# A change to a kernel

A Trainium2 kernel in raw Bass. Each change is traced through the code before it is run; then its result is given, and at the end why.

## The inputs

From the reference program:

~~~python
D_MODEL = 1024
BATCH = 1
SEQ = 512
DEPTH = 1
HEAD_DIM = 64
A_GROUPS = ((128, 1), (512, 4), (2048, 16))
A_HEADS = 4
B_Q_HEADS = 8
B_KV_HEADS = 2
B_GROUP = B_Q_HEADS // B_KV_HEADS
B_WINDOW = 128
C_HEADS = 4
X_HEADS = 4
MEM_LEN = 256
D_FF = -(-8 * D_MODEL // (3 * 256)) * 256
NUM_BUCKETS = 32
MAX_DISTANCE = 2048
BLOCK = 128
N_A_BIAS = len(A_GROUPS) * A_HEADS
N_BIAS_HEADS = N_A_BIAS + B_Q_HEADS
FGATE_BIAS = 3.0
NEG_INF = -1e30
LN_EPS = 1e-5
ALPHA = (2 * DEPTH) ** 0.25
BETA = (8 * DEPTH) ** -0.25
IN_SPLITS = (
    len(A_GROUPS) * A_HEADS * HEAD_DIM,
    len(A_GROUPS) * A_HEADS * HEAD_DIM,
    len(A_GROUPS) * A_HEADS * HEAD_DIM,
    B_Q_HEADS * HEAD_DIM,
    B_KV_HEADS * HEAD_DIM,
    B_KV_HEADS * HEAD_DIM,
    C_HEADS * HEAD_DIM,
    C_HEADS * HEAD_DIM,
    C_HEADS * HEAD_DIM,
    C_HEADS,
    3 * D_MODEL,
)
IN_WIDTH = sum(IN_SPLITS)
SPLIT_POINTS = [int(p) for p in np.cumsum(IN_SPLITS)[:-1]]
~~~

The reference program's inputs, by name, type and shape:

~~~text
x: float32 [1, 512, 1024]
mem: float32 [1, 256, 1024]
w_in: float32 [1, 1024, 6916]
b_in: float32 [1, 6916]
attn_sinks: float32 [1, 8]
w_branch_a: float32 [1, 256, 1024]
w_branch_b: float32 [1, 512, 1024]
w_branch_c: float32 [1, 256, 1024]
w_mix_out: float32 [1, 1024, 1024]
ln1_g: float32 [1, 1024]
ln1_b: float32 [1, 1024]
w_xq: float32 [1, 1024, 256]
w_xkv: float32 [1, 1024, 512]
w_xo: float32 [1, 256, 1024]
ln2_g: float32 [1, 1024]
ln2_b: float32 [1, 1024]
w_ffn_in: float32 [1, 1024, 5632]
w_ffn_out: float32 [1, 2816, 1024]
ln3_g: float32 [1, 1024]
ln3_b: float32 [1, 1024]
rel_bias: float32 [32, 20]
~~~

## The kernel

This version passes the check below. Parts that the changes do not touch are left out, as marked.

~~~python
from contextlib import ExitStack
import numpy as np
import concourse.bass as bass
from concourse import mybir
from concourse.alu_op_type import AluOpType as ALU
F32 = mybir.dt.float32
F32R = mybir.dt.float32r
BF16 = mybir.dt.bfloat16
ACT = mybir.ActivationFunctionType
P = 128
D = 1024
SEQ = 512
MEM = 256
DH = 64
KT = D // P
TT = SEQ // P
N_AH, N_G = 4, 3
N_BH, N_BKV, N_CH, N_XH = 8, 2, 4, 4
D_FF = 2816
N_BIAS = N_G * N_AH + N_BH
N_BUCKETS, MAX_DIST = 32, 2048
ALPHA = 2.0 ** 0.25
LN_EPS = 1e-5
SCALE = DH ** -0.5
MASK = -1e30
HUGE = 3e38
QA, KA, VA0 = 0, 768, 1536
QB, KB, VB0 = 2304, 2816, 2944
QC, KC, VC0 = 3072, 3328, 3584
GATES = 3844
IN_W = GATES + 3 * D
VBC_N = 128 + 256 + 4
SEG1, SEG4, SEG16 = 3 * P - 1, 2 * P - 1, 2 * P - 1
SEG_N = SEG1 + SEG4 + SEG16
PT_SLOTS = 4
TAB_A_AFTER, TAB_B_AFTER = 7, 9
SEG_CUT = 448
ROW_COPIES = 16
LINE_PAD = 112
PAD_LINE = 488
N_TAB_A = 3 * (P // ROW_COPIES)
N_TAB_ALL = N_TAB_A + P // ROW_COPIES
def t5_bucket(dist):
    exact = N_BUCKETS // 2
    safe = np.maximum(dist, exact).astype(np.float32)
    large = exact + (np.log(safe / exact) / np.log(MAX_DIST / exact) * (N_BUCKETS - exact)).astype(np.int32)
    return np.where(dist < exact, dist, np.minimum(large, N_BUCKETS - 1)).astype(np.int32)
def table_constants():
    d1 = 2 * P - 1 - np.arange(SEG1)
    d4 = P - 1 - np.arange(SEG4)
    dist = np.concatenate([d1, 4 * d4, 4 * d4])
    bucket = t5_bucket(np.maximum(dist, 0))
    one_hot = (np.arange(N_BUCKETS)[:, None] == bucket[None]).astype(np.float32)
    a1 = np.where((d1 >= 0) & (d1 <= 128), 0.0, MASK)
    b1 = np.where((d1 >= 0) & (d1 <= 127), 0.0, MASK)
    a4 = np.where(d4 >= 0, 0.0, MASK)
    a16 = np.where((d4 >= 0) & (d4 % 4 == 0), 0.0, MASK)
    heads = [np.concatenate([b1 if h >= N_G * N_AH else a1, a4, a16]) for h in range(N_BIAS)]
    return one_hot, np.stack(heads).astype(np.float32)
T_QA, T_KA, T_KC, T_QB, T_N = 0, 6, 12, 16, 22
T_KB, T_QC, T_MASK, T_RECIP, T_WIDE = T_KA, T_KA + 2, T_KC + 2, T_QA + 2, T_QA + 4
OUT_TILES = [0, 1, T_QB, T_QB + 1, T_QB + 2, T_QB + 3, T_QC, T_QC + 1]
N_OUT_AB = 5
PV0 = 0
PV12 = 2
PQA = 6
PVBC = 18
PQB = 22
PG = 31
PM = 63
PKX = 71
PVX = 73
PXQ = 75
PXO = 77
PF = 79
PO = PF + 2 * (D_FF // P)
P_END = PO + D_FF // P
N_PAIR = D // 256
FF_T = D_FF // P
FF_PAIR = FF_T // 2
FRONT = ([("piece", 18), ("scores", 0), ("piece", 19), ("scores", 1), ("piece", 20), ("scores", 2), ("piece", 21),
          ("scores", 3), ("piece", 22), ("piece", 23), ("piece", 24), ("forward", 0), ("piece", 25), ("piece", 26),
          ("piece", 27), ("back", 0), ("piece", 28), ("piece", 29), ("piece", 30)])
MIX_ORDER = [2, 3, 0, 1]
N_TAIL = 6
def band_at(t):
    return 0 if t == 0 else P + (t - 1) * 256
N_SELF = 12
N_GROUP_PAIRS = 22
C_AT = [0, 128, 384, 768]
C_SCORES_AT = [10, 12, 14, 16]
def band_groups(base):
    own = [base + band_at(t) + (P if t else 0) for t in range(TT)]
    prev = [None] + [base + band_at(t) for t in range(1, TT)]
    return [([own[0], prev[1], own[1], prev[2]], [(0, 0, 256, 0), (1, 256, 256, 128)]),
            ([own[2], prev[3], own[3]], [(2, 0, 256, 256), (3, 256, 128, 384)])]
def head_units(h):
    base = 2048 * h
    return ([("A0", h, 0, 0, 128, base), ("A0", h, 1, 128, 256, base + 128)],
            [("A0", h, 2, 0, 256, base + 384), ("A0", h, 3, 256, 256, base + 640)],
            [("A1", h, s, s * P, P, base + 896 + s * P) for s in range(TT)],
            [("A2", h, s, s * P, P, base + 1408 + s * P) for s in range(TT)])
# ... lines 103 to 105 left out
        base, pair, part = 2048 * h, h - h % 2, h % 2
# ... lines 107 to 139 left out
def make_cross_jobs():
    jobs = []
    for half in range(2):
        base = 2048 * half
        banks = [[("X", h, 2 * half + i, 256 * i, 256, base + 512 * h + 256 * i) for i in range(2)] for h in range(N_XH)]
        groups = [([base + 512 * h + x for x in (0, 256, P, 256 + P)], [(0, 0, 256, 0), (1, 256, 256, 0)],
                   "X", h, True, True) for h in range(N_XH)]
        jobs.append((banks, groups, sum(banks, [])))
    return jobs
def front_for_splitters():
    order, split = [], PVBC
    for i, (what, n) in enumerate(FRONT):
        nxt = n if what == "piece" else min(m for w, m in FRONT[i:] if w == "piece")
        if what in ("scores", "piece") and nxt + 1 > split:
            split = nxt + 1
            order.append(("split", split))
        order.append((what, n))
    return order
def side_work(jobs):
    side = [[] for _ in range(N_GROUP_PAIRS)]
    for j in range(4, N_SELF):
        first = 2 * j - 7 if j < 8 else C_SCORES_AT[j - 8]
        for b in range(len(jobs[j][0])):
            side[first + b // 2].append((j, b))
    return side
def build_layer(nc, A, out):
    JOBS = make_jobs() + make_cross_jobs()
    SIDE = side_work(JOBS)
    N_JOB = len(JOBS)
# ... lines 169 to 194 left out
            acc_end.append(None)
            acc_kind.append((kind, h, j))
        acc_of[n] = acc_open[key]
        if last:
            acc_end[acc_open[key]] = n
    N_ACC = len(acc_end)
    N_XACC = 2 * N_XH
    FIRST_X = N_ACC - N_XACC
    N_OUT = FIRST_X // 2
    out_begin = [min(n for n in acc_of if acc_of[n] == 2 * k) // 2 for k in range(N_OUT)]
    out_end = [max(acc_end[2 * k], acc_end[2 * k + 1]) // 2 for k in range(N_OUT)]
    xaccs_ended = {n: [m for m in range(FIRST_X, N_ACC) if acc_end[m] in (n, n + 1)] for n in range(0, len(group_list), 2)}
    def acc_bank(m):
        return 6 + (m if m >= FIRST_X else m // 2) % 2
    w_in = A["w_in"][0].rearrange("(k p) n -> p k n", p=P)
    w_mix = A["w_mix_out"][0].rearrange("(k p) n -> p k n", p=P)
    w_br = [A[f"w_branch_{x}"][0].rearrange("(k p) n -> p k n", p=P) for x in "abc"]
    w_xkv = A["w_xkv"][0].rearrange("(k p) n -> p k n", p=P)
    w_xq = A["w_xq"][0].rearrange("(k p) n -> p k n", p=P)
    w_xo = A["w_xo"][0].rearrange("(k p) n -> p k n", p=P)
    w_f1 = A["w_ffn_in"][0].rearrange("(k p) n -> p k n", p=P)
    w_f2 = A["w_ffn_out"][0].rearrange("(k p) n -> p k n", p=P)
    rows1 = nc.dram_tensor("rows1", (N_AH + N_BH, ROW_COPIES, SEG1), F32, kind="Internal")
    rows4 = nc.dram_tensor("rows4", (N_AH, ROW_COPIES, SEG4), F32, kind="Internal")
    rows16 = nc.dram_tensor("rows16", (N_AH, ROW_COPIES, SEG16), F32, kind="Internal")
    with ExitStack() as ctx:
        def sem(name):
            return ctx.enter_context(nc.semaphore(name))
        def sb(name, shape, dt=F32, stack=None):
            return (stack or ctx).enter_context(nc.sbuf_tensor(name, shape, dt))
        sb("pad_base", [P, 96])
        raw = [sb(f"raw{i}", [P, 2048]) for i in range(2)]
        w_hi = [sb(f"w_hi{i}", [P, 1024], F32R) for i in range(2)]
        w_lo = [sb(f"w_lo{i}", [P, 1024], F32R) for i in range(2)]
        xt_hi = sb("xt_hi", [P, KT, SEQ], F32R)
        xt_lo = sb("xt_lo", [P, KT, SEQ], F32R)
        ident = sb("ident", [P, P])
        spread = sb("spread", [P, 516], BF16)
        upper = sb("upper", [P, 256], BF16)
        bias_t = sb("bias_t", [P, 54])
        sink = sb("sink", [P, N_BH])
        neg_sink = sb("neg_sink", [P, N_BH])
        stat_a = sb("stat_a", [P, TT, N_G, 2, N_AH])
        stat_nat = sb("stat_nat", [P, TT, N_G, 2, N_AH])
        comb_min = sb("comb_min", [P, TT, N_AH])
        comb_e = sb("comb_e", [P, TT, N_G, N_AH])
        comb_z = sb("comb_z", [P, TT, N_G, N_AH])
        factor = sb("factor", [P, TT, N_G, N_AH])
        factor_s = sb("factor_s", [P, 2, TT, N_AH])
        nmax = sb("nmax", [P, 64])
        psum_ = sb("psum_", [P, 64])
        rsum = sb("rsum", [P, 64])
        esink = sb("esink", [P, N_BH * TT])
        fl = sb("fl", [P, 3, TT, N_CH])
        logf = sb("logf", [P, TT, N_CH])
        lparts = sb("lparts", [P, 3, TT * N_CH], BF16)
        cum = sb("cum", [P, TT, N_CH])
        cum3 = sb("cum3", [P, TT, 3, N_CH])
        cparts = sb("cparts", [P, TT, N_CH, 3], BF16)
        gates_t = sb("gates_t", [P, SEQ], BF16)
        pick = sb("pick", [P, 2, N_CH // 2], BF16)
        row_sum = sb("row_sum", [P, TT, 2])
        neg_mean = sb("neg_mean", [P, TT])
        sq_sum = sb("sq_sum", [P, TT])
        var = sb("var", [P, TT])
        rstd = sb("rstd", [P, TT])
        half = sb("half", [P, 1])
        sb("pad_line", [P, PAD_LINE])
        with ExitStack() as st:
            memt_hi = sb("memt_hi", [P, KT, MEM], F32R, st)
            memt_lo = sb("memt_lo", [P, KT, MEM], F32R, st)
        sa = sb("sa", [P, 2, 512])
        ht = sb("ht", [P, 512])
        sb("hold_mem", [P, 2 * KT * MEM - 3 * 512])
        with ExitStack() as st:
            qk = sb("qk", [P, T_N, SEQ], F32, st)
            va = sb("va", [P, TT, 768], F32, st)
            vbc = sb("vbc", [P, TT, VBC_N], F32, st)
            sb("pad_vbc", [P, LINE_PAD], F32, st)
            tab1 = sb("tab1", [P, N_AH + N_BH, 256], F32, st)
            tab4 = sb("tab4", [P, N_AH, P], F32, st)
            tab16 = sb("tab16", [P, N_AH, P], F32, st)
            prob = sb("prob", [P, 4, 2048], F32, st)
            pt = sb("pt", [P, PT_SLOTS, 512], F32, st)
        causal = qk[:, T_MASK, :]
        with ExitStack() as st:
            sb("hold_qk", [P, T_N * SEQ + TT * 768 + TT * VBC_N + LINE_PAD], F32, st)
            mem_nat = sb("mem_nat", [P, 2, D], F32, st)
            sb("hold_tab", [P, (N_AH + N_BH) * 256 - 2 * D + 2 * N_AH * P], F32, st)
            x_nat = sb("x_nat", [P, TT, D], F32, st)
            one_hot = sb("one_hot", [N_BUCKETS, SEG_N], F32, st)
            seg_mask = sb("seg_mask", [N_BIAS, SEG_N], F32, st)
            seg_row = sb("seg_row", [N_BIAS, SEG_N], F32, st)
            b_rows = sb("b_rows", [54, P], F32, st)
            rel = sb("rel", [N_BUCKETS, N_BIAS], F32, st)
            sb("hold_p", [P, 4 * 2048 - TT * D - 3 * SEG_N - P - N_BIAS], F32, st)
            bv = sb("bv", [P, 768 + VBC_N], F32, st)
            parts = sb("parts", [P, 3, TT * N_G * 2 * N_AH], BF16, st)
            rest = sb("rest", [P, TT * N_G * 2 * N_AH], F32, st)
            moved = sb("moved", [P, TT * 2 * 24], F32, st)
            shift = sb("shift", [P, 896], BF16, st)
        PAD_V = TT * (768 + VBC_N) - KT * SEQ + LINE_PAD
        with ExitStack() as keep:
            resid = sb("resid", [P, TT, D], F32, keep)
            gb = sb("gb", [P, 2, D], F32, keep)
            squares = sb("squares", [P, D], BF16, keep)
            with ExitStack() as st:
                sg = sb("sg", [P, 6, 512], F32, st)
                mt = sb("mt", [P, 3, 512], F32, st)
            with ExitStack() as st:
# ... lines 305 to 331 left out
        ps = ctx.enter_context(nc.psum_tensor("ps", [P, 8, 512], F32))
# ... lines 333 to 349 left out
        dve_step = sem("dve_step")
# ... lines 351 to 360 left out
        rows_done, y_done, mean_done, sq_done, rstd_done, norm_done, gb_in = (
            sem("rows_done"), sem("y_done"), sem("mean_done"), sem("sq_done"), sem("rstd_done"), sem("norm_done"), sem("gb_in"))
# ... lines 363 to 366 left out
        def stat_col(kind, h, t):
            if kind == "X":
                return 48 + 8 * (t // 2) + 2 * h + t % 2
            return {"B": 0, "C": 32}[kind] + h * TT + t
        POOL_SCALES = (1, 3)
        def prob_at(kind, at, cols):
            return (probx if kind == "X" else prob)[:, at // 2048, at % 2048:at % 2048 + cols]
        def scale_units(j):
            for kind, h, t, _, cols, at in JOBS[j][2]:
                if kind == "A0":
                    f = factor[:, t, 0, h:h + 1]
                elif kind in ("A1", "A2"):
                    f = factor_s[:, 0 if kind == "A1" else 1, t, h:h + 1]
                else:
                    n = stat_col(kind, h, t)
                    f = rsum[:, n:n + 1]
                yield prob_at(kind, at, cols), f
        def scaled_before(j):
            scaled = [k for k in range(N_JOB) if k < N_AH or k >= N_SELF]
            return sum(len(JOBS[k][2]) for k in scaled if k <= j and (k in POOL_SCALES) == (j in POOL_SCALES))
        def scaled_for(j, g):
            read = (3, 8, 8, 12)[g] if j < N_AH else 2 * (g + 1)
            after = len(JOBS[j][2]) - read
            return scaled_before(j) - after
        def exps_of(j):
            return units_before[(j | 1) + 1 if JOBS[j][1][0][2] == "C" else j + 1]
        RECIP_AT = [n + 1 for n in out_begin[N_AH:]]
        SUMS_AT = {j: 2 * j - 4 if j < 8 else C_SCORES_AT[j - 7] + 1 for j in [4, 5, 6, 7, 8, 10]}
        def score_bank(j, b):
            return b
        def acc_half(kind, h):
            i = (h + (kind in ("A1", "A2"))) % 2
            return slice(64 * i, 64 * i + 64)
        def pt_count(n):
            first_x = groups_before[N_SELF]
            if n >= first_x:
                return pt_act, (first_x + 1) // 2 + n - first_x + 1
            return (pt_act, pt_dve)[n % 2], n // 2 + 1
        def split_slot(p):
            for first, n, hi, lo in ((PM + 2, 4, x_hi, x_lo), (PKX, 2, k_hi, k_lo), (PXQ, 3, c_hi, c_lo), (PXO + 1, 1, k_hi, k_lo)):
                if first <= p < first + n:
                    return hi[:, p - first, :], lo[:, p - first, :]
            if PF + 2 <= p < PF + 4:
                return c_hi[:, PF + 3 - p, :], c_lo[:, PF + 3 - p, :]
            if PO + FF_T - N_TAIL <= p < PO + FF_T - 2:
                i = 2 * (p - (PO + FF_T - N_TAIL))
                return (x[:, i:i + 2, :].rearrange("p k c -> p (k c)") for x in (xt_hi, xt_lo))
            return w_hi[p % 2][:, :], w_lo[p % 2][:, :]
# ... lines 415 to 449 left out
        def is_tile_piece(p):
            return PQA <= p < PVBC or PQB <= p < PM or PKX <= p < PVX or PXQ <= p < PXO or PF <= p < PO
        def chunk_of(p):
            return p // 2 if p < PQB + 4 else (PQB + 4) // 2 if p == PQB + 4 else (p + 1) // 2
        def piece_place(p):
            c = chunk_of(p)
            first = 2 * c if p <= PQB + 4 else 2 * c - 1
            return p - first, c % 2
        def last_piece(c):
            return 2 * c + 1 if c < 13 else 2 * c
# ... lines 460 to 494 left out
        CG, CM, CF, CO = 16, 32, 40, 40 + 2 * FF_PAIR
# ... lines 496 to 501 left out
        G_ARR = [32, 64]
        block = ctx.enter_context(nc.Block())
        @block.sync
        def _(sp):
# ... lines 506 to 511 left out
            def load(c):
                if c >= 2:
                    sp.wait_ge(lo_done, last_piece(c - 2) + 1)
                for dst, src in chunk_loads(c):
                    sp.dma_start(dst, src).then_inc(raw_in[c % 2], 16)
# ... lines 517 to 525 left out
            def tables(tab, rows, h0, nh, width, cols):
                for a in range(0, P, ROW_COPIES):
                    src = bass.AP(rows, h0 * ROW_COPIES * width + P - 1 - a,
                                  [[width - 1, ROW_COPIES], [ROW_COPIES * width, nh], [1, cols]])
                    sp.dma_start(tab[a:a + ROW_COPIES, h0:h0 + nh, :], src).then_inc(table_in, 16)
# ... lines 531 to 552 left out
            for c in range(CM, CF):
                load(c)
                if c == CM:
# ... lines 556 to 558 left out
                    for i, w in enumerate(("ln1_g", "ln1_b")):
                        sp.dma_start(gb[:, i, :], A[w][0:1, :].to_broadcast([P, D])).then_inc(gb_in, 16)
            sp.wait_ge(norm_done, TT)
            for i, w in enumerate(("ln2_g", "ln2_b")):
                sp.dma_start(gb[:, i, :], A[w][0:1, :].to_broadcast([P, D])).then_inc(gb_in, 16)
            for i in range(FF_PAIR):
                for q in range(2):
                    sp.wait_ge(lo_done, i * 4 + (PF + 2 * q - 2))
                    n0 = i * 256 + q * D_FF
                    sp.dma_start(raw[q][:, :].rearrange("p (k c) -> p k c", k=KT),
                                 w_f1[:, :, n0:n0 + 256]).then_inc(raw_in[q], 16)
            sp.wait_ge(norm_done, 2 * TT)
            for i, w in enumerate(("ln3_g", "ln3_b")):
                sp.dma_start(gb[:, i, :], A[w][0:1, :].to_broadcast([P, D])).then_inc(gb_in, 16)
            for n in range(FF_PAIR):
                sp.wait_ge(lo_done, PO + 2 * n - 2)
                sp.dma_start(raw[n % 2][:, :].rearrange("p (k c) -> p k c", k=2),
                             w_f2[:, 2 * n:2 * n + 2, :]).then_inc(raw_in[n % 2], 16)
            for t in range(TT - 1):
                sp.wait_ge(norm_done, 2 * TT + t + 1)
                sp.dma_start(out[0, t * P:(t + 1) * P, :], resid[:, t, :]).then_inc(stored, 16)
            for c in range(2):
                sp.wait_ge(norm_done, 3 * TT + c)
                cols = slice(512 * c, 512 * c + 512)
                sp.dma_start(out[0, (TT - 1) * P:, cols], resid[:, TT - 1, cols]).then_inc(stored, 16)
            sp.wait_ge(stored, 16 * (TT + 1))
        @block.gpsimd
        def _(pool):
# ... lines 587 to 616 left out
            def scale_probs(j):
                for v, f in scale_units(j):
                    pool.tensor_scalar(v, v, f, None, ALU.mult).then_inc(prob_pool, 1)
            pool.wait_ge(factor_ready, 2)
            for j in POOL_SCALES:
                scale_probs(j)
            def widen(k):
                kind, h, _ = acc_kind[2 * k]
                c = stat_col(kind, h, 0)
                pool.wait_ge(rsum_ready, k - N_AH + 1)
                if k - 2 >= N_AH:
                    pool.wait_ge(recip_ps, k - 2 - N_AH + 1)
                pool.tensor_copy(qk[:, T_WIDE + k % 2, :].rearrange("p (t h d) -> p t h d", t=TT, h=2),
                                 rsum[:, c:c + 2 * TT].rearrange("p (h t) -> p t h", t=TT).unsqueeze(3).to_broadcast([P, TT, 2, DH])
                                 ).then_inc(recip_wide, 1)
# ... lines 632 to 646 left out
            for n in range(3 * TT):
                t = n % TT
                pool.wait_ge(var_done, n + 1)
                pool.tensor_tensor(rstd[:, t:t + 1], var[:, t:t + 1], half[:, 0:1], ALU.pow).then_inc(rstd_done, 1)
        @block.scalar
        def _(act):
            def split(p):
                c = chunk_of(p)
                if p == 0:
                    act.wait_ge(first_in, 16)
                else:
                    act.wait_ge(raw_in[c % 2], arrive_at[c])
                if p >= 2:
                    act.wait_ge(piece_done, slot_spent(p))
                src, hi, _ = raw_piece(p)
                act.copy(hi, src).then_inc(hi_done, 1)
            def turn_drain(n, count):
                t, hf = n // 2, n % 2
                act.wait_ge(turned, count + 1)
                act.copy(xt_hi[:, 4 * hf:4 * hf + 4, t * P:(t + 1) * P],
                         ps[:, 2 * t + hf, :].rearrange("p (k c) -> p k c", k=4)).then_inc(turn_hi, 1)
# ... lines 668 to 683 left out
            def pt_drain(n):
                if pt_count(n)[0] is pt_act:
                    j, g = group_list[n]
                    act.wait_ge(pt_ps, n + 1)
                    if n >= PT_SLOTS:
                        act.wait_ge(av_done, n - PT_SLOTS + 1)
                    w = P * len(JOBS[j][1][g][0])
                    dst = ptx if j >= N_SELF else pt
                    act.copy(dst[:, n % PT_SLOTS, 0:w], ps[:, 4 + n % 2, 0:w]).then_inc(pt_act, 1)
            def first_part(k):
                act.wait_ge(av_done, acc_end[2 * k] + 1)
                half_ = acc_half("A0", k)
                act.copy(qk[half_, k // 2, :], ps[half_, acc_bank(2 * k), :]).then_inc(acc_act, 1)
            def recip_copy(k):
                act.wait_ge(recip_ps, k - N_AH + 1)
                act.wait_ge(acc_dve, k - 1)
                act.copy(qk[:, T_RECIP + k % 2, :], ps[:, acc_bank(2 * k + 2), :]).then_inc(recip_out, 1)
            def cross_hi(m):
                _, h, j = acc_kind[m]
                half_ = slice(64 * (h % 2), 64 * (h % 2) + 64)
                act.wait_ge(av_done, acc_end[m] + 1)
                q0 = 256 * (j - N_SELF)
                act.copy(ox_hi[half_, h // 2, q0:q0 + 256], ps[half_, acc_bank(m), 0:256]).then_inc(acc_act, 1)
# ... lines 707 to 720 left out
            for what, n in front_for_splitters():
# ... lines 722 to 726 left out
                elif what == "piece":
                    if n == 22:
                        act.wait_ge(abs_ready, 1)
                        act.activation(fl[:, 1, :, :], fl[:, 0, :, :], ACT.Exp).then_inc(act_f, 1)
                        act.wait_ge(act_f, 1)
                        act.activation(fl[:, 2, :, :], fl[:, 1, :, :], ACT.Ln, bias=1.0).then_inc(act_f, 1)
                elif what == "forward":
                    act.wait_ge(diff_ready, 1)
                    act.activation(comb_e[:, :, :, :], comb_e[:, :, :, :], ACT.Exp).then_inc(comb_exp, 1)
            def out_hi(m):
                act.copy(o_hi[:, m, :], qk[:, OUT_TILES[m], :]).then_inc(o_hi_done, 1)
# ... lines 738 to 768 left out
            def gate_split(i, q, wrap):
                p = PG + q
                c = q // 2
                slot = c % 2
                base = arrive_at[CG - 2 + slot]
                within = {0: 16, 1: 16, 2: 32, 3: 64}[c]
                act.wait_ge(raw_in[slot], (i + wrap) * G_ARR[slot] + (base + within))
                act.wait_ge(piece_done, (i + wrap) * 8 + (p - 1))
                v = raw[slot][:, :].rearrange("p (k c) -> p k c", k=KT)[:, :, (q % 2) * P:(q % 2 + 1) * P]
                act.copy(w_hi[p % 2][:, :].rearrange("p (k c) -> p k c", k=KT), v).then_inc(hi_done, 1)
# ... lines 779 to 787 left out
            def square(n):
                t = n % TT
                act.wait_ge(mean_done, n + 1)
                act.activation(squares[:, :], resid[:, t, :], ACT.Square, bias=neg_mean[:, t:t + 1],
                               accum_out=sq_sum[:, t:t + 1]).then_inc(sq_done, 1)
                act.wait_ge(sq_done, n + 1)
                act.activation(var[:, t:t + 1], sq_sum[:, t:t + 1], ACT.Copy, scale=1.0 / D, bias=LN_EPS).then_inc(var_done, 1)
            def turn_tile(k, t):
                for hf in range(2):
                    turn_drain(2 * t + hf, 2 * TT * k + 2 * t + hf)
# ... lines 798 to 833 left out
            F_BASE = [arrive_at[CF - 2], arrive_at[CF - 1]]
            def ffn_split(i, q, wrap):
                p = PF + q
                slot = (q // 2) % 2
                act.wait_ge(raw_in[slot], (i + wrap) * 16 + (F_BASE[slot] + 16))
                act.wait_ge(piece_done, (i + wrap) * 4 + (p - 1))
                v = raw[slot][:, :].rearrange("p (k c) -> p k c", k=KT)[:, :, (q % 2) * P:(q % 2 + 1) * P]
                act.copy(w_hi[p % 2][:, :].rearrange("p (k c) -> p k c", k=KT), v).then_inc(hi_done, 1)
            def ffn_iteration(i, first=False, last=False):
                for q in range(4):
                    if last and q == 3:
                        split(PO)
                    elif not (first and q < 3):
                        ffn_split(i, (q + 1) % 4, (q + 1) // 4)
                    if q < 2:
                        act.wait_ge(piece_done, i * 4 + (PF + q + 1))
                        if not first:
                            act.wait_ge(h_done, i * 2)
                        act.activation(sa[:, q, :], ps[:, q, :], ACT.Silu).then_inc(silu_done, 1)
            ffn_iteration(0, first=True)
            with act.Fori(1, FF_PAIR - 1) as i:
# ... lines 855 to 861 left out
        def _(dve):
            chain = [0]
            def link(ins):
                chain[0] += 1
                ins.then_inc(dve_step, 1)
                dve.wait_ge(dve_step, chain[0])
            def f32(ap):
                return ap.bitcast(F32)
            def rest_of(p):
                dve.wait_ge(hi_done, p + 1)
                src, hi, lo = raw_piece(p)
                dve.tensor_tensor(lo, src, f32(hi), ALU.subtract).then_inc(lo_done, 1)
            def turn_drain(n, count):
                t, hf = n // 2, n % 2
                dve.wait_ge(turn_hi, count + 1)
                at = (slice(None), slice(4 * hf, 4 * hf + 4), slice(t * P, (t + 1) * P))
                dve.tensor_tensor(xt_lo[at], ps[:, 2 * t + hf, :].rearrange("p (k c) -> p k c", k=4),
                                  f32(xt_hi[at]), ALU.subtract).then_inc(turn_lo, 1)
            def split3(dst, src, tmp):
                link(dve.tensor_copy(dst[:, 0, :], src))
                link(dve.tensor_tensor(tmp, src, dst[:, 0, :], ALU.subtract))
                link(dve.tensor_copy(dst[:, 1, :], tmp))
                link(dve.tensor_tensor(tmp, tmp, dst[:, 1, :], ALU.subtract))
                return dve.tensor_copy(dst[:, 2, :], tmp)
            def strided(bank):
                return ps[:, bank, :].rearrange("p (i s) -> p s i", s=4)
            def drain_piece(p):
                if p == PV0 + 1:
                    dve.wait_ge(piece_done, p + 1)
                    for b in range(2):
                        dve.tensor_tensor(va[:, 2 * b:2 * b + 2, 0:256], ps[:, b, :].rearrange("p (t c) -> p t c", t=2),
                                          bv[:, 0:256].unsqueeze(1).broadcast_to([P, 2, 256]), ALU.add).then_inc(proj_out, 1)
                elif p == PV12 + 3:
                    dve.wait_ge(piece_done, p + 1)
                    for t in range(TT):
                        dve.tensor_tensor(va[:, t, 256:768], ps[:, 2 + t, :], bv[:, 256:768], ALU.add).then_inc(proj_out, 1)
                elif PQA <= p < PVBC:
                    n = p - PQA
                    dve.wait_ge(piece_done, p + 1)
                    bank = (6, 7, 0, 1)[n % 4]
                    if n < 6:
                        if n % 6 < 2:
                            dst, src = qk[:, n, :], ps[:, bank, :]
                        else:
                            dst, src = qk[:, n, :].rearrange("p (s i) -> p s i", s=4), strided(bank)
                        dve.tensor_scalar(dst, src, bias_t[:, n:n + 1], SCALE, ALU.add, ALU.mult).then_inc(proj_out, 1)
                    else:
                        dst, src = qk[:, T_KA + n - 6, :], ps[:, bank, :]
                        if n % 6 >= 2:
                            dst, src = dst.rearrange("p (s i) -> p s i", s=4), strided(bank)
                        dve.tensor_scalar(dst, src, bias_t[:, n:n + 1], None, ALU.add).then_inc(proj_out, 1)
                elif p == PVBC + 3:
                    dve.wait_ge(piece_done, p + 1)
                    for t in range(TT):
                        dve.tensor_tensor(vbc[:, t, :], ps[:, 4 + t, 0:VBC_N], bv[:, 768:768 + VBC_N], ALU.add).then_inc(proj_out, 1)
                    dve.wait_ge(proj_out, 18 + 4)
                    dve.scalar_tensor_tensor(out=fl[:, 0, :, :], in0=vbc[:, :, 384:388], scalar=-1.0,
                                             in1=vbc[:, :, 384:388], op0=ALU.mult, op1=ALU.min).then_inc(abs_ready, 1)
                elif PQB <= p < PG:
                    n = p - PQB
# ... lines 922 to 930 left out
                    elif n < 7:
                        tile, col = (T_QB + n, 18 + n) if n < 4 else (T_QC + n - 5, 24 + n - 5)
                        dve.tensor_scalar(qk[:, tile, :], ps[:, bank, :], bias_t[:, col:col + 1], SCALE,
                                          ALU.add, ALU.mult).then_inc(proj_out, 1)
                    else:
                        dve.tensor_scalar(qk[:, T_KC + n - 7, :], ps[:, bank, :], bias_t[:, 26 + n - 7:27 + n - 7], None,
                                          ALU.add).then_inc(proj_out, 1)
            def scores_out(j, banks=None):
                for b in banks or range(len(JOBS[j][0])):
# ... lines 940 to 962 left out
            def sums_out(j):
                kind = JOBS[j][1][0][2]
                h0 = JOBS[j][1][0][3]
                c = stat_col(kind, h0, 0)
                v = slice(c, c + 2 * TT)
                dve.wait_ge(exp_done, exps_of(j))
                if kind == "B":
                    dve.wait_ge(esink_done, h0 + 2)
                    link(dve.tensor_tensor(psum_[:, v], psum_[:, v], esink[:, v], ALU.add))
                dve.reciprocal(rsum[:, v], psum_[:, v]).then_inc(rsum_ready, 1)
            def scale_probs(j, part=slice(0, None)):
                for v, f in list(scale_units(j))[part]:
                    dve.tensor_scalar(v, v, f, None, ALU.mult).then_inc(prob_dve, 1)
            def pt_drain(n):
                if pt_count(n)[0] is pt_dve:
                    j, g = group_list[n]
                    dve.wait_ge(pt_ps, n + 1)
                    if n >= PT_SLOTS:
                        dve.wait_ge(av_done, n - PT_SLOTS + 1)
                    w = P * len(JOBS[j][1][g][0])
                    dst = ptx if j >= N_SELF else pt
                    dve.tensor_copy(dst[:, n % PT_SLOTS, 0:w], ps[:, 4 + n % 2, 0:w]).then_inc(pt_dve, 1)
            def cross_lo(m):
                _, h, j = acc_kind[m]
                half_ = slice(64 * (h % 2), 64 * (h % 2) + 64)
                dve.wait_ge(acc_act, N_AH + m - FIRST_X + 1)
                q0 = 256 * (j - N_SELF)
                cols = slice(q0, q0 + 256)
                dve.tensor_tensor(ox_lo[half_, h // 2, cols], ps[half_, acc_bank(m), 0:256], f32(ox_hi[half_, h // 2, cols]),
                                  ALU.subtract).then_inc(oxl_done, 1)
            def out_drain(k):
# ... lines 994 to 996 left out
                if kind == "A0":
# ... lines 998 to 1000 left out
                    dve.tensor_tensor(o, ps[acc_half("A1", h), bank, :].rearrange("p (s i) -> p i s", s=4), o,
                                      ALU.add).then_inc(acc_dve, 1)
                else:
                    dve.wait_ge(recip_out, k - N_AH + 1)
                    tile = {"B": T_QB, "C": T_QC}[kind] + h // 2
                    dve.tensor_tensor(qk[:, tile, :], ps[:, bank, :], qk[:, T_RECIP + k % 2, :], ALU.mult).then_inc(acc_dve, 1)
            for n in range(2 * TT):
                turn_drain(n, n)
                if n == 1:
                    rest_of(0)
            def small_tables():
                dve.wait_ge(seg_ps, 3)
                dve.tensor_copy(bias_t[:, :], ps[:, 6, 448:502]).then_inc(seg_ready, 1)
                dve.tensor_tensor(seg_row[:, 0:SEG_CUT], ps[0:N_BIAS, 7, 0:SEG_CUT], seg_mask[:, 0:SEG_CUT], ALU.add).then_inc(seg_ready, 1)
                dve.tensor_tensor(seg_row[:, SEG_CUT:SEG_N], ps[0:N_BIAS, 6, 0:SEG_N - SEG_CUT], seg_mask[:, SEG_CUT:SEG_N],
                                  ALU.add).then_inc(seg_ready, 1)
                link(dve.tensor_scalar(neg_sink[:, :], sink[:, :], -1.0, None, ALU.mult))
                dve.wait_ge(seg_ready, 1)
# ... lines 1019 to 1033 left out
            for what, n in front_for_splitters():
# ... lines 1035 to 1038 left out
                elif what == "piece":
# ... lines 1040 to 1043 left out
                    if n == 23:
# ... lines 1045 to 1049 left out
                        split3(lparts, logf[:, :, :].rearrange("p t h -> p (t h)"),
                               fl[:, 0, :, :].rearrange("p t h -> p (t h)")).then_inc(lparts_ready, 1)
                    if n == 23:
                        dve.wait_ge(exp_done, units_before[N_AH])
                        split3(parts, stat_a[:, :, :, :, :].rearrange("p t g d h -> p (t g d h)"), rest[:, :]).then_inc(parts_ready, 1)
                elif what == "forward":
                    dve.wait_ge(cum_ps, 1)
# ... lines 1057 to 1063 left out
                    link(dve.tensor_tensor(left, left, cparts[:, :, :, 1], ALU.subtract))
                    dve.tensor_copy(cparts[:, :, :, 2], left).then_inc(cum_ready, 1)
                    dve.wait_ge(moved_ps, 1)
                    link(dve.tensor_copy(moved[:, :], ps[:, 0, 0:192]))
# ... lines 1068 to 1075 left out
                    dve.tensor_tensor(comb_e[:, :, :, :], comb_min[:, :, :].unsqueeze(2).broadcast_to([P, TT, N_G, N_AH]),
                                      stat_nat[:, :, :, 0, :], ALU.subtract).then_inc(diff_ready, 1)
                    dve.wait_ge(comb_exp, 1)
                    link(dve.tensor_tensor(comb_z[:, :, :, :], comb_e[:, :, :, :], stat_nat[:, :, :, 1, :], ALU.mult))
# ... lines 1080 to 1087 left out
                elif what == "back":
                    dve.wait_ge(cumt_ps, 1)
                    dve.wait_ge(const_ready, 6)
                    for at in (0, 64):
                        dve.tensor_copy(gates_t[at:at + 3 * N_CH, :], ps[at:at + 3 * N_CH, 3, :]).then_inc(cumt_out, 1)
                    dve.wait_ge(back_ps, 1)
                    link(dve.tensor_copy(moved[:, 0:96], ps[:, 2, 0:96]))
                    msw = moved[:, 0:96].rearrange("p (g s c h) -> p g s c h", g=2, s=TT, c=3)
                    for g in range(2):
                        link(dve.tensor_tensor(factor_s[:, g, :, :], msw[:, g, :, 0, :], msw[:, g, :, 1, :], ALU.add))
                        dve.tensor_tensor(factor_s[:, g, :, :], factor_s[:, g, :, :], msw[:, g, :, 2, :], ALU.add).then_inc(factor_ready, 1)
            def out_lo(m):
                dve.wait_ge(o_hi_done, m - N_OUT_AB + 1)
                dve.tensor_tensor(o_lo[:, m, :], qk[:, OUT_TILES[m], :], f32(o_hi[:, m, :]), ALU.subtract).then_inc(o_lo_done, 1)
# ... lines 1102 to 1120 left out
            def gate_rest(i, q, wrap):
                p = PG + q
                slot = (q // 2) % 2
                dve.wait_ge(hi_done, (i + wrap) * 8 + (p + 1))
                v = raw[slot][:, :].rearrange("p (k c) -> p k c", k=KT)[:, :, (q % 2) * P:(q % 2 + 1) * P]
                s = p % 2
                dve.tensor_tensor(w_lo[s][:, :].rearrange("p (k c) -> p k c", k=KT), v,
                                  f32(w_hi[s][:, :]).rearrange("p (k c) -> p k c", k=KT), ALU.subtract).then_inc(lo_done, 1)
            MERGE_STEPS = 6
            def gate_iteration(i, last):
                for q in range(8):
                    if 0 < q < 7:
                        gate_rest(i, q + 1, 0)
                    if q >= 6:
# ... lines 1135 to 1142 left out
                        if not (isinstance(i, int) and step(0) == 0):
                            dve.wait_ge(merge_step, step(0))
                        dve.tensor_tensor(mt[:, 0, :], ps[:, banks[0], :], sg[:, b, :], ALU.mult).then_inc(merge_step, 1)
                        dve.tensor_tensor(mt[:, 1, :], ps[:, banks[1], :], sg[:, 2 + b, :], ALU.mult).then_inc(merge_step, 1)
                        if last:
                            rest_of(PM + b)
                        else:
                            gate_rest(i, b, 1)
                        dve.tensor_tensor(mt[:, 2, :], ps[:, banks[2], :], sg[:, 4 + b, :], ALU.mult).then_inc(
                            merged_even if b == 0 else merged_odd, 1)
                        dve.wait_ge(merge_step, step(2))
                        dve.tensor_tensor(mt[:, 0, :], mt[:, 0, :], mt[:, 1, :], ALU.add).then_inc(merge_step, 1)
                        dve.wait_ge(merge_step, step(3))
                        dve.wait_ge(merged_even if b == 0 else merged_odd, i + 1)
                        dve.tensor_tensor(mt[:, 0, :], mt[:, 0, :], mt[:, 2, :], ALU.add).then_inc(merge_step, 1)
                        dve.wait_ge(merge_step, step(4))
                        dve.tensor_copy(mh, mt[:, 0, :]).then_inc(merge_step, 1)
                        dve.wait_ge(merge_step, step(5))
                        dve.tensor_tensor(ml, mt[:, 0, :], f32(mh), ALU.subtract).then_inc(merge_step, 1)
            gate_iteration(0, False)
            with dve.Fori(1, N_PAIR - 1) as i:
                gate_iteration(i, False)
            gate_iteration(N_PAIR - 1, True)
            def norm_sums(n):
                t = n % TT
                if n == 0:
                    dve.wait_ge(resid_in, 16)
                for c in range(2):
                    if (t, c) == (TT - 1, 1):
                        dve.wait_ge(piece_done, (PM + KT, PXO + 2, P_END)[n // TT])
                    else:
                        dve.wait_ge(rows_done, (2 * TT - 1) * (n // TT) + 2 * t + c + 1)
                    v = resid[:, t, c * 512:(c + 1) * 512]
                    dve.scalar_tensor_tensor(out=v, in0=v, scalar=ALPHA, in1=ps[:, 2 * t + c, :], op0=ALU.mult, op1=ALU.add,
                                             accum_out=row_sum[:, t, c:c + 1]).then_inc(y_done, 1)
                dve.wait_ge(y_done, 2 * n + 2)
                dve.tensor_scalar(neg_mean[:, t:t + 1], row_sum[:, t, 0:1], row_sum[:, t, 1:2], -1.0 / D, ALU.add,
                                  ALU.mult).then_inc(mean_done, 1)
            def norm_last(n):
                t = n % TT
                link(dve.scalar_tensor_tensor(out=sa[:, :, :].rearrange("p a c -> p (a c)"), in0=resid[:, t, :],
                                              scalar=neg_mean[:, t:t + 1], in1=gb[:, 0, :], op0=ALU.add, op1=ALU.mult))
                dve.wait_ge(sq_done, n + 1)
                dve.wait_ge(rstd_done, n + 1)
                for c in range(2):
                    cols = slice(512 * c, 512 * c + 512)
                    dve.scalar_tensor_tensor(out=resid[:, t, cols], in0=sa[:, c, :], scalar=rstd[:, t:t + 1], in1=gb[:, 1, cols],
                                             op0=ALU.mult, op1=ALU.add).then_inc(norm_done, 1)
            def norm_out(n):
                t = n % TT
                v = resid[:, t, :]
                if t == 0:
                    dve.wait_ge(gb_in, 32 * (n // TT + 1))
                dve.wait_ge(sq_done, n + 1)
                link(dve.scalar_tensor_tensor(out=v, in0=v, scalar=neg_mean[:, t:t + 1], in1=gb[:, 0, :], op0=ALU.add, op1=ALU.mult))
                dve.wait_ge(rstd_done, n + 1)
                dve.scalar_tensor_tensor(out=v, in0=v, scalar=rstd[:, t:t + 1], in1=gb[:, 1, :], op0=ALU.mult,
                                         op1=ALU.add).then_inc(norm_done, 1)
            def turn_tile(k, t):
                for hf in range(2):
                    turn_drain(2 * t + hf, 2 * TT * k + 2 * t + hf)
            for p in range(PM + 2, PKX + 2):
                rest_of(p)
            norm_sums(0)
            norm_out(0)
            norm_sums(1)
            norm_out(1)
            turn_tile(1, 0)
            norm_sums(2)
            norm_out(2)
            turn_tile(1, 1)
            norm_sums(3)
            norm_out(3)
            rest_of(PVX)
            turn_tile(1, 2)
            rest_of(PVX + 1)
            dve.memset(zero[:, :], 0.0).then_inc(zero_ready, 1)
            for n in range(2):
                dve.wait_ge(piece_done, PKX + n + 1)
                dve.tensor_copy(kx[:, n, :], ps[:, n, 0:MEM]).then_inc(memkv_out, 1)
                rest_of(PXQ + n)
            dve.wait_ge(piece_done, PVX + 2)
            dve.tensor_copy(vx[:, :, :], ps[:, 2, :].rearrange("p (m c) -> p m c", m=2)).then_inc(memkv_out, 1)
            rest_of(PXO)
            rest_of(PXO + 1)
            def queries_out(half_t):
                for n in range(2):
                    if half_t == 0:
                        dve.wait_ge(xq_ps, n + 1)
                    else:
                        dve.wait_ge(piece_done, PXQ + n + 1)
                    dve.tensor_scalar(qx[:, n, 256 * half_t:256 * half_t + 256], ps[:, 4 + 2 * half_t + n, 0:256], SCALE, None,
                                      ALU.mult).then_inc(xq_out, 1)
            def head_scaled(j, h):
                c = stat_col("X", h, 2 * (j - N_SELF))
                dve.wait_ge(exp_done, units_before[j] + 2 * (h + 1))
                dve.reciprocal(rsum[:, c:c + 2], psum_[:, c:c + 2]).then_inc(rsum_ready, 1)
                dve.wait_ge(rsum_ready, N_OUT - N_AH + N_XH * (j - N_SELF) + h + 1)
                scale_probs(j, slice(2 * h, 2 * h + 2))
# ... lines 1242 to 1279 left out
            def ffn_rest(i, q, wrap):
                p = PF + q
                slot, s = (q // 2) % 2, p % 2
                dve.wait_ge(hi_done, (i + wrap) * 4 + (p + 1))
                v = raw[slot][:, :].rearrange("p (k c) -> p k c", k=KT)[:, :, (q % 2) * P:(q % 2 + 1) * P]
                dve.tensor_tensor(w_lo[s][:, :].rearrange("p (k c) -> p k c", k=KT), v,
                                  f32(w_hi[s][:, :]).rearrange("p (k c) -> p k c", k=KT), ALU.subtract).then_inc(lo_done, 1)
            def ffn_iteration(i, first=False, last=False):
                for q in range(4):
# ... lines 1289 to 1292 left out
                    if q >= 2:
# ... lines 1294 to 1299 left out
                        if not (first and b == 0):
                            dve.wait_ge(ffn_step, i * 4 + 2 * b)
                            dve.wait_ge(h_done, i * 2 + b)
                        dve.tensor_tensor(ht[:, :], ps[:, 2 + b, :], sa[:, b, :], ALU.mult).then_inc(ffn_step, 1)
                        dve.wait_ge(ffn_step, i * 4 + (2 * b + 1))
                        dve.tensor_copy(hh, ht[:, :]).then_inc(ffn_step, 1)
# ... lines 1306 to 1313 left out
            for t in range(TT):
# ... lines 1315 to 1317 left out
                else:
                    dve.wait_ge(mean_done, 3 * TT)
                    norm_last(2 * TT + t)
        @block.tensor
        def _(pe):
            def mm3(dst, a_hi, a_lo, b_hi, b_lo, start, stop):
                pe.matmul(dst, a_hi, b_hi, start=start, stop=False)
                pe.matmul(dst, a_lo, b_hi, start=False, stop=False)
                return pe.matmul(dst, a_hi, b_lo, start=False, stop=stop)
            def tile_piece(p, bank, a_hi=xt_hi, a_lo=xt_lo, cols=slice(0, SEQ), at=0, signal=True):
                wh, wl = (w.rearrange("p (k c) -> p k c", k=KT) for w in split_slot(p))
                n = cols.stop - cols.start
                for k in range(KT):
                    ins = mm3(ps[:, bank, at:at + n], wh[:, k, :], wl[:, k, :], a_hi[:, k, cols], a_lo[:, k, cols],
                              k == 0, k == KT - 1)
                if signal:
                    ins.then_inc(piece_done, 1)
                return ins
            def natural(x, k, t):
                return x[:, k, t * P:(t + 1) * P]
            def residue(x, k, s):
                return x[:, k, s:s + 4 * (P - 1) + 1:4]
            def v_piece(p, k0, nk, cols, place, pick, x_hi=xt_hi, x_lo=xt_lo, tiles=TT):
                s = p % 2
                wh, wl = (w[s][:, 0:nk * cols].rearrange("p (k c) -> p k c", k=nk) for w in (w_hi, w_lo))
                for kk in range(nk):
                    k = k0 + kk
                    for t in range(tiles):
                        bank, c0, first, last = place(t)
                        ins = mm3(ps[:, bank, c0:c0 + cols], pick(x_hi, k, t), pick(x_lo, k, t), wh[:, kk, :], wl[:, kk, :],
                                  k == 0, k == KT - 1)
                ins.then_inc(piece_done, 1)
            def turn(src, t, bank):
                for hf in range(2):
                    for k in range(4):
                        ins = pe.transpose(ps[:, bank + hf, k * P:(k + 1) * P], src[:, t, (4 * hf + k) * P:(4 * hf + k + 1) * P],
                                           ident[:, :])
                    yield ins
            pe.wait_ge(const_ready, 1)
            def piece_zero(t):
                pe.wait_ge(turn_lo, 2 * t + 2)
                return v_piece_two(pe, 0, w_hi, w_lo, xt_hi, xt_lo, ps, 0, (t,), lambda t: (t // 2, 256 * (t % 2)), mm3, natural)
            def turn_x(t):
                pe.wait_ge(x_in[t], 16)
                for ins in turn(x_nat, t, 2 * t):
                    ins.then_inc(turned, 1)
            def keep_warm(n):
                for _ in range(n):
                    pe.matmul(ps[:, 7, 0:P], ident[:, :], ident[:, :], start=True, stop=True)
# ... lines 1367 to 1418 left out
            def key_gates(h, n):
                half_ = slice(64 * (h % 2), 64 * (h % 2) + 64)
                return pick[half_, h % 2, h // 2:h // 2 + 1].to_broadcast([64, P]), gates_t[half_, 0:n]
# ... lines 1422 to 1443 left out
            def v_tile(kind, h, kb):
                if kind == "A0":
                    return va[:, kb, h * DH:(h + 1) * DH]
                if kind in ("A1", "A2"):
                    g = int(kind[1])
                    return va[:, kb, 256 * g + h * DH:256 * g + (h + 1) * DH]
                if kind == "B":
                    return vbc[:, kb, (h // 4) * DH:(h // 4 + 1) * DH]
                if kind == "C":
                    return vbc[:, kb, 128 + h * DH:128 + (h + 1) * DH]
                return vx[:, kb, h * DH:(h + 1) * DH]
# ... lines 1455 to 1467 left out
            def turn_recip(k):
                pe.wait_ge(recip_wide, k - N_AH + 1)
                pe.wait_ge(acc_dve, k)
                for t in range(TT):
                    cols = slice(t * P, (t + 1) * P)
                    ins = pe.transpose(ps[:, acc_bank(2 * k + 2), cols], qk[:, T_WIDE + k % 2, cols], ident[:, :])
                ins.then_inc(recip_ps, 1)
# ... lines 1475 to 1601 left out
            def rows_part(p, k, t, n, a_hi, a_lo, start, stop):
                w_h, w_l = split_slot(p)
                cols = slice(n * 512, (n + 1) * 512)
                rows = slice(t * P, (t + 1) * P)
                return mm3(ps[:, 2 * t + n, :], a_hi[:, k, rows], a_lo[:, k, rows], w_h[:, cols], w_l[:, cols], start, stop)
# ... lines 1607 to 1625 left out
            def turn_tile(k, t):
                pe.wait_ge(norm_done, TT * (k - 1) + t + 1)
                pe.wait_ge(y_done, 2 * (TT * (k - 1) + t + 1))
                for ins in turn(resid, t, 2 * t):
                    ins.then_inc(turned, 1)
# ... lines 1631 to 1660 left out
            def queries(half_t):
                for n in range(2):
                    pe.wait_ge(lo_done, PXQ + n + 1)
                    ins = tile_piece(PXQ + n, 4 + 2 * half_t + n, cols=slice(256 * half_t, 256 * half_t + 256), signal=False)
                    ins.then_inc(xq_ps if half_t == 0 else piece_done, 1)
# ... lines 1666 to 1702 left out
            def ffn_piece(i, q):
                p = PF + q
                pe.wait_ge(lo_done, i * 4 + (p + 1))
                wh, wl = (w[p % 2][:, :].rearrange("p (k c) -> p k c", k=KT) for w in (w_hi, w_lo))
                for k in range(KT):
                    ins = mm3(ps[:, q, :], wh[:, k, :], wl[:, k, :], xt_hi[:, k, :], xt_lo[:, k, :], k == 0, k == KT - 1)
                ins.then_inc(piece_done, 1)
# ... lines 1710 to 1740 left out
_INS = ["x", "mem", "w_in", "b_in", "attn_sinks", "w_branch_a", "w_branch_b", "w_branch_c", "w_mix_out", "ln1_g", "ln1_b",
        "w_xq", "w_xkv", "w_xo", "ln2_g", "ln2_b", "w_ffn_in", "w_ffn_out", "ln3_g", "ln3_b", "rel_bias"]
def kernel(**inputs):
    import concourse.bacc as _bacc
    from concourse.bass_utils import run_bass_kernel_spmd as _run
    nc = _bacc.Bacc("TRN2", target_bir_lowering=False, num_devices=1)
    arrays = {f"in_{name}": np.ascontiguousarray(inputs[name]) for name in _INS}
    arrays["in_one_hot"], arrays["in_seg_mask"] = table_constants()
    aps = {name[3:]: nc.dram_tensor(name, a.shape, mybir.dt.from_np(a.dtype), kind="ExternalInput").ap()
           for name, a in arrays.items()}
    out = nc.dram_tensor("out", (1, SEQ, D), F32, kind="ExternalOutput").ap()
    build_layer(nc, aps, out)
    r = _run(nc, [arrays], core_ids=[0])
    return r.results[0]["out"]
~~~

## The check

Each version is built for the chip and then run in the instruction-level simulator with its race detector on. The run must end, and the outputs must be finite and agree with the reference within bounds. A version can fail by a data race, a semaphore race, a deadlock, NaN or inf, wrong values, a read of memory that it has not written, or a refusal by the build. The simulator fills memory that was never written with NaN and refuses most reads of bytes that still belong to an earlier tile.

## Change 1, to the kernel above

~~~diff
--- before.py
+++ after.py
@@ -38,6 +38,7 @@
 ROW_COPIES = 16
 LINE_PAD = 112
 PAD_LINE = 488
+HOLD_SMALL = 320
 N_TAB_A = 3 * (P // ROW_COPIES)
 N_TAB_ALL = N_TAB_A + P // ROW_COPIES
 def t5_bucket(dist):
@@ -234,32 +235,35 @@
         bias_t = sb("bias_t", [P, 54])
         sink = sb("sink", [P, N_BH])
         neg_sink = sb("neg_sink", [P, N_BH])
-        stat_a = sb("stat_a", [P, TT, N_G, 2, N_AH])
-        stat_nat = sb("stat_nat", [P, TT, N_G, 2, N_AH])
-        comb_min = sb("comb_min", [P, TT, N_AH])
-        comb_e = sb("comb_e", [P, TT, N_G, N_AH])
-        comb_z = sb("comb_z", [P, TT, N_G, N_AH])
-        factor = sb("factor", [P, TT, N_G, N_AH])
-        factor_s = sb("factor_s", [P, 2, TT, N_AH])
         nmax = sb("nmax", [P, 64])
         psum_ = sb("psum_", [P, 64])
         rsum = sb("rsum", [P, 64])
-        esink = sb("esink", [P, N_BH * TT])
-        fl = sb("fl", [P, 3, TT, N_CH])
-        logf = sb("logf", [P, TT, N_CH])
-        lparts = sb("lparts", [P, 3, TT * N_CH], BF16)
-        cum = sb("cum", [P, TT, N_CH])
-        cum3 = sb("cum3", [P, TT, 3, N_CH])
-        cparts = sb("cparts", [P, TT, N_CH, 3], BF16)
-        gates_t = sb("gates_t", [P, SEQ], BF16)
-        pick = sb("pick", [P, 2, N_CH // 2], BF16)
         row_sum = sb("row_sum", [P, TT, 2])
         neg_mean = sb("neg_mean", [P, TT])
         sq_sum = sb("sq_sum", [P, TT])
         var = sb("var", [P, TT])
         rstd = sb("rstd", [P, TT])
         half = sb("half", [P, 1])
-        sb("pad_line", [P, PAD_LINE])
+        with ExitStack() as st:
+            stat_a = sb("stat_a", [P, TT, N_G, 2, N_AH], F32, st)
+            stat_nat = sb("stat_nat", [P, TT, N_G, 2, N_AH], F32, st)
+            comb_min = sb("comb_min", [P, TT, N_AH], F32, st)
+            comb_e = sb("comb_e", [P, TT, N_G, N_AH], F32, st)
+            comb_z = sb("comb_z", [P, TT, N_G, N_AH], F32, st)
+            factor = sb("factor", [P, TT, N_G, N_AH], F32, st)
+            factor_s = sb("factor_s", [P, 2, TT, N_AH], F32, st)
+            esink = sb("esink", [P, N_BH * TT], F32, st)
+            fl = sb("fl", [P, 3, TT, N_CH], F32, st)
+            logf = sb("logf", [P, TT, N_CH], F32, st)
+            lparts = sb("lparts", [P, 3, TT * N_CH], BF16, st)
+            cum = sb("cum", [P, TT, N_CH], F32, st)
+            cum3 = sb("cum3", [P, TT, 3, N_CH], F32, st)
+            cparts = sb("cparts", [P, TT, N_CH, 3], BF16, st)
+            gates_t = sb("gates_t", [P, SEQ], BF16, st)
+            pick = sb("pick", [P, 2, N_CH // 2], BF16, st)
+            sb("pad_line", [P, PAD_LINE], F32, st)
+        norm_part = sb("norm_part", [P, D])
+        sb("hold_small", [P, HOLD_SMALL])
         with ExitStack() as st:
             memt_hi = sb("memt_hi", [P, KT, MEM], F32R, st)
             memt_lo = sb("memt_lo", [P, KT, MEM], F32R, st)
@@ -1193,10 +1197,14 @@
                 v = resid[:, t, :]
                 if t == 0:
                     dve.wait_ge(gb_in, 32 * (n // TT + 1))
+                dve.wait_ge(mean_done, n + 1)
+                if n:
+                    dve.wait_ge(norm_done, n)
+                link(dve.scalar_tensor_tensor(out=norm_part[:, :], in0=v, scalar=neg_mean[:, t:t + 1], in1=gb[:, 0, :], op0=ALU.add,
+                                              op1=ALU.mult))
                 dve.wait_ge(sq_done, n + 1)
-                link(dve.scalar_tensor_tensor(out=v, in0=v, scalar=neg_mean[:, t:t + 1], in1=gb[:, 0, :], op0=ALU.add, op1=ALU.mult))
                 dve.wait_ge(rstd_done, n + 1)
-                dve.scalar_tensor_tensor(out=v, in0=v, scalar=rstd[:, t:t + 1], in1=gb[:, 1, :], op0=ALU.mult,
+                dve.scalar_tensor_tensor(out=v, in0=norm_part[:, :], scalar=rstd[:, t:t + 1], in1=gb[:, 1, :], op0=ALU.mult,
                                          op1=ALU.add).then_inc(norm_done, 1)
             def turn_tile(k, t):
                 for hf in range(2):
~~~

### Trace

1. The diff, hunk by hunk.
 - Constant `HOLD_SMALL = 320`.
 - Allocation: sixteen small tensors (`stat_a` through `pick`) and `pad_line` move below `half` into an inner `ExitStack`. When it closes, `norm_part` [P, 1024] F32 and `hold_small` [P, 320] take their place. `nmax`, `psum_`, `rsum`, `row_sum`, `neg_mean`, `sq_sum`, `var`, `rstd` and `half` stay permanent.
 - `norm_out`: new waits `mean_done >= n + 1` and, for n > 0, `norm_done >= n`. The first pass writes `norm_part` instead of `v` and moves above the `sq_done` wait. The second pass reads `norm_part` and writes `v`.

2. Is the replaced region as large as its replacement? In bytes per partition: `stat_a` 384, `stat_nat` 384, `comb_min` 64, `comb_e`, `comb_z` and `factor` 192 each, `factor_s` 128, `esink` 128, `fl` 192, `logf` 64, `lparts` 96, `cum` 64, `cum3` 192, `cparts` 96, `gates_t` 1024, `pick` 8. That is 3400, and `pad_line` adds 1952 for 5352. If each tensor is rounded to 32 bytes, `pick` takes 32 and the sum is 5376. The new pair is 4096 + 1280 = 5376. Growth is 0 with such rounding and 24 bytes without. In neither case do later tensors start inside the old small tensors.

3. Does the total still fit? With 32-byte rounding: `pad_base` 384, `raw` 16384, `w_hi` and `w_lo` 16384, `xt` 32768, `ident` 512, `spread` 1056, `upper` 512, `bias_t` 224, the sinks 64 give 68288. The three 64-column tensors add 768, and the six statistics with `half` add 192, giving 69248. The region of step 2 makes 74624 and the `memt`/`hold_mem` region of 16384 makes 91008. The attention stack is 45056 + 12288 + 6208 + 448 + 12288 + 2048 + 2048 + 32768 + 8192 = 121344. The peak of this stack is 212352. The Trainium skill's SBUF page gives about 208 KiB usable, so roughly 500 bytes are left. The other overlays have left-out members, but their growth is the same 0 or 24 bytes. Space closes.

4. Which live data does `norm_part` cover? It covers bytes 0 to 4096 of the region: every moved small tensor and the start of `pad_line`. Its first write is in `norm_out(0)`. So all readers and writers of the small tensors must be finished by then, and none may come later.

5. PE readers: `key_gates` reads `pick` and `gates_t` for kind C scores; the cumulative and statistics matmuls use `lparts`, `cparts` and similar, in partly unseen lines. `norm_sums(0)` precedes `norm_out(0)` and waits `rows_done >= 1`, raised by PE for the mix projection. That projection uses the branch outputs, so it follows attention in PE's program. The skill says on its TensorE page that matmuls complete in program order. A PE completion there covers the earlier PE reads. Closed by `dve.wait_ge(rows_done, ...)`.

6. Pool readers: `scale_units` gives Pool `factor` and `factor_s` for jobs 1 and 3. Each operation raises `prob_pool`, and PE needs the scaled probabilities before transposing them; `scaled_for` counts exactly these. The PE wait is in left-out lines (`turn_probs`), but the data flow runs Pool to PE to `rows_done` to DVE. Pool's initialisation of `pick` and `gates_t` is counted by `const_ready`; DVE waits for 6 before its copies into `gates_t`.

7. ACT accesses: `comb_e` Exp raises `comb_exp`, which DVE waits for. `esink` is covered by `esink_done >= h0 + 2`, reaching 8 for h0 = 6. The `stat_a` results are covered by `exp_done >= units_before[N_AH]` before `split3(parts, ...)`. The two `fl` activations raise `act_f`; DVE's wait before `logf` lies in left-out lines 1045 to 1049. No later stage needs these.

8. DVE's own accesses: can an early DVE read or write still be in flight at `norm_out(0)`? The skill warns that a DVE queue alone does not make a same-engine dependency safe. The last writers raise `factor_ready`, `cumt_out` and `cum_ready`, which feed Pool or PE and return through `rows_done`. The printed intermediate combination steps are linked, and `sums_out` links its `esink` read. The `mean_done` wait just before also requires completions of recent DVE work. No open access is shown.

9. Late uses under the old names: cross attention uses `stat_col("X", ...)` = 48 to 63 in `nmax`, `psum_` and `rsum`, all kept permanent. The normalisations use `row_sum`, `neg_mean`, `sq_sum`, `var`, `rstd` and `half`, also permanent. `half` is written early by Pool, so putting it inside the overlay would have broken `pow`; it is outside. Nothing printed reads a moved tensor after attention.

10. `norm_out` at n = 0. `norm_sums(0)` waits `y_done >= 2`, then writes `neg_mean[:, 0:1]` and raises `mean_done` to 1. The first pass waits `gb_in >= 32` and `mean_done >= 1`, so `v`, `neg_mean` and `gb` are complete. It now overlaps ACT's `square(0)`, but both only read `resid` tile 0. Could the second pass overwrite `v` under ACT? `dve.wait_ge(sq_done, n + 1)` still stands before it. `link` completes `norm_part` before its read and finishes the first pass's read of `v`.

11. n = 1: `norm_part` is rewritten after norm 0's second pass has read it. `norm_done >= 1` comes from that very instruction, so the write waits. Middle, n = 4: `gb_in >= 64`, `mean_done >= 5`, `norm_done >= 4`, all produced earlier. The sync queue reloads `gb` at `norm_done >= 4`, which covers all its readers, since each first pass is linked ahead of its second. Last use, n = 10: `mean_done >= 11`, `norm_done >= 10`; ten second passes precede it. The loop lines 1315 to 1317 are left out, but the printed `else` shows `norm_last` takes tile 3 and `mean_done` 12. `norm_last` uses `sa`, untouched.

12. Can the added waits deadlock or be met by other increments? Both semaphores are raised by DVE instructions already issued in program order, one per norm before the final two halves, so thresholds equal exact counts. The `link` count is unchanged, one per `norm_out`, outside the loops.

13. Operand legality and values: `norm_part[:, :]` is [P, 1024] F32, like `v` and `gb[:, 0, :]`; both SBUF inputs start at partition 0, so the skill's quadrant hazard does not arise. The arithmetic, (v + neg_mean) * g, then * rstd + b, is unchanged. PE's `turn_tile` and the output stores still wait on `norm_done`, raised by the pass that writes `v`.

14. Weighing: no fault was found. The riskiest access is the first `norm_part` write over `gates_t`, `pick` and `factor`; it is closed by `dve.wait_ge(rows_done, ...)` in `norm_sums(0)`. Next is the reuse of the single buffer, closed by `dve.wait_ge(norm_done, n)`. The remaining doubt is ordering in the left-out attention lines. The forecast is a pass.

Verdict before the run: it passes the check (chance of passing: 93 in 100).

### Result

The version passed the check. It also gave the right result on a Trainium2 chip.

## Why change 1 passed

A near version failed with a data race:

~~~text
RaceCondition: Single-core race (core 0)
READ(neg_mean) without proper synchronization with prior op WRITE(neg_mean) which is DVE instruction #487, but this READ is only synchronized with DVE instructions through #486.
Prior Instruction I-2128 : DVE TensorScalarPtr wait:S[y_done]>=2 out=[dt.float32@neg_mean_set:[[4, 128], [1, 1]]] in=[dt.float32@row_sum_set:[[8, 128], [1, 1]], dt.float32@row_sum_set+1:[[8, 128], [1, 1]], -0.0009765625] op0=AluOpType.add reverse0=False op1=AluOpType.mult reverse1=False apply_transpose=False is_tensor_scalar_addr=False is_scalar_tensor_tensor=False is_tensor_tensor_scan=False negate_second_output=False  update:S[mean_done]++1
[cut]
~~~

From that version to this one (the hunks that bear on the fault; 3 others are left out):

~~~diff
--- before.py
+++ after.py
@@ -1194,10 +1198,12 @@
                 if t == 0:
                     dve.wait_ge(gb_in, 32 * (n // TT + 1))
-                part = sa[:, :, :].rearrange("p a c -> p (a c)")
-                link(dve.scalar_tensor_tensor(out=part, in0=v, scalar=neg_mean[:, t:t + 1], in1=gb[:, 0, :], op0=ALU.add,
+                dve.wait_ge(mean_done, n + 1)
+                if n:
+                    dve.wait_ge(norm_done, n)
+                link(dve.scalar_tensor_tensor(out=norm_part[:, :], in0=v, scalar=neg_mean[:, t:t + 1], in1=gb[:, 0, :], op0=ALU.add,
                                               op1=ALU.mult))
                 dve.wait_ge(sq_done, n + 1)
                 dve.wait_ge(rstd_done, n + 1)
-                dve.scalar_tensor_tensor(out=v, in0=part, scalar=rstd[:, t:t + 1], in1=gb[:, 1, :], op0=ALU.mult,
+                dve.scalar_tensor_tensor(out=v, in0=norm_part[:, :], scalar=rstd[:, t:t + 1], in1=gb[:, 1, :], op0=ALU.mult,
                                          op1=ALU.add).then_inc(norm_done, 1)
             def turn_tile(k, t):
~~~

The easiest place to break is the early first pass in `norm_out`. `norm_sums(n)` issues the `tensor_scalar` that writes `neg_mean[:, t:t + 1]` and raises `mean_done`; shortly after, DVE reads that column as a scalar. In the kernel before the change, `dve.wait_ge(sq_done, n + 1)` stood before the read, and ACT's `square(n)` itself waits `mean_done >= n + 1`, so the write was covered through ACT. Moving the pass above that wait removes the cover. `dve.wait_ge(mean_done, n + 1)` restores it directly.

The near version has the early pass without that wait. Its message names the pair: the write with `update:S[mean_done]++1` is DVE instruction #487, and the `neg_mean` read is synchronized only through #486. The rule comes from the message and from the Trainium skill's VectorE page: DVE's DRAIN does not make a same-engine read-after-write safe, and a `[P,1]` statistic used as the next operation's scalar was measured stale.

The later overwrite of `resid` keeps its `sq_done` wait, so ACT has finished reading. `dve.wait_ge(norm_done, n)` protects the reuse of `norm_part`. The overlay over the attention statistics is likely ordered through `rows_done`, whose increments are all left out.

The trace in hindsight. Step 10 decided it: it names `mean_done >= 1` as what completes `neg_mean` before the early read, and keeps `sq_done` before the overwrite of `v`. Step 11 closes the reuse of `norm_part`. The closing step ranks the overlay as riskiest, while the near run shows the exposed read was `neg_mean`. The recounts hold for the attention stack: 3400 + 1952 = 5352, 5376 with rounding, peak 212352, roughly 500 left. Step 3 is false where it says that the other overlays have left-out members: the one from `hold_qk` to `shift` is printed in full. With the same 32-byte rounding it takes 121376 bytes, 32 more than the attention stack, so roughly 450 are left there and the space still closes. Steps 5 to 8 rest partly on left-out attention and `rows_done` lines, and step 9 assumes an early Pool write of `half` that is not printed. The pass settles these orders and the space for the checker; the chip run shows a right result there, not the absence of every race.

To carry over. When a DVE instruction is moved above a wait on another engine, list what that wait covered indirectly, here the same engine's own write of a `[P, 1]` scalar, and check that a direct wait on the producer's semaphore, or another wait or an explicit drain that covers it, replaces it.
